# A change to a kernel

A Trainium2 kernel in raw Bass. Each change is traced through the code before it is run; then its result is given, and at the end why.

## The inputs

From the reference program:

~~~python
D_MODEL = 2048
BATCH = 1
SEQ = 256
DEPTH = 1
RET_HEADS = 4
RET_HEAD_DIM = 256
RET_WIDTH = RET_HEADS * RET_HEAD_DIM
RET_CHUNK = 128
RET_ROPE_THETA = 10000.0
MOBA_HEADS = 8
MOBA_HEAD_DIM = 128
MOBA_WIDTH = MOBA_HEADS * MOBA_HEAD_DIM
MOBA_BLOCK = 256
MOBA_TOPK = 3
MOBA_Q_CHUNK = 64
ROPE_THETA = 500000.0
ROT_DIM = MOBA_HEAD_DIM // 4
D_FF = 5632
CONV_WIDTH = 3
EPS = 1e-6
IN_SIZES = (RET_WIDTH, RET_WIDTH, RET_WIDTH, RET_WIDTH,
            MOBA_WIDTH, MOBA_WIDTH, MOBA_WIDTH,
            D_MODEL, D_MODEL)
IN_TOTAL = sum(IN_SIZES)
BRANCH_WIDTH = 1024
N_BRANCH = 3
A_HEADS = 8
A_KV_HEADS = 2
A_HEAD_DIM = 128
A_WIDTH = A_HEADS * A_HEAD_DIM
IDX_HEADS = 16
IDX_DIM = 64
TOPK_MAX = 256
IDX_SCALE = (IDX_DIM ** -0.5) * (IDX_HEADS ** -0.5)
A_SCALE = A_HEAD_DIM ** -0.5
B_HEADS = 8
B_Q_RANK = 512
B_KV_RANK = 256
B_NOPE = 128
B_ROPE = 64
B_QK_DIM = B_NOPE + B_ROPE
B_V = 128
B_WIDTH = B_HEADS * B_V
B_SCALE = B_QK_DIM ** -0.5
ROPE_THETA_2 = 10000.0
def setup_inputs(seed=0):
    out = dict(first_inputs(seed))
    for name, value in second_inputs(seed + 1).items():
        if name != "x":
            out[name + "_2"] = value
    return out
def setup_inputs(seed=0):
    import zlib
    import numpy as np
    out = dict(_drawn_inputs(seed))
    spreads = {}
    factors = {'ret_norm_w': 3.061,
     'conv_b': 6.304,
     'norm_g_2': 5.932,
     'mem_norm_g_2': 8.0,
     'a_q_norm_g_2': 8.0,
     'a_k_norm_g_2': 8.0,
     'b_q_lat_norm_g_2': 8.0,
     'b_kv_lat_norm_g_2': 8.0,
     'b_q_norm_g_2': 8.0,
     'b_k_norm_g_2': 8.0,
     'c_q_norm_g_2': 8.0,
     'c_k_norm_g_2': 8.0}
    for name, (base, spread) in spreads.items():
        noise = np.random.default_rng([zlib.crc32(name.encode()), seed]).standard_normal(out[name].shape)
        drawn = base * np.exp(spread * noise) if base else spread * noise
        out[name] = __import__('jax').numpy.asarray(drawn.astype(out[name].dtype))
    for name, factor in factors.items():
        out[name] = (out[name] * factor).astype(out[name].dtype)
    return out
~~~

## The kernel

This version passes the check below. Parts that the changes do not touch are left out, as marked.

~~~python
from contextlib import ExitStack
import concourse.bass as bass
import numpy as np
from concourse import mybir
F32 = mybir.dt.float32
F32R = mybir.dt.float32r
I32 = mybir.dt.int32
ALU = mybir.AluOpType
ACT = mybir.ActivationFunctionType
AX_X = mybir.AxisListType.X
ds = bass.ds
P = 128
# ... lines 13 to 16 left out
CH = 512
GK = 2
KT = D // P
RING = 4
# ... lines 21 to 26 left out
GD = KT // GK
# ... lines 28 to 36 left out
PHASES = [
# ... lines 38 to 42 left out
    ("merge_a", NCH * (GD + GW), 2 * NCH), ("gates_b", 2 * GD, 2), ("up_b", NCH * GW, NCH), ("out2", NCH * GD, NCH)]
GROUP0, PROD0 = {}, {}
_g = _n = 0
for _name, _groups, _prods in PHASES:
    GROUP0[_name], PROD0[_name] = _g, _n
# ... lines 48 to 101 left out
class At:
    def __init__(self, base, i=0, per=0):
        self.base, self.i, self.per = base, i, per
    def count(self, k=0):
        return self.base + k + self.i * self.per if self.per else self.base + k
    def slot(self, k):
        return (self.base + k) % RING
    def turn(self, k):
        n = (self.base + k) // RING
        return n + self.i * (self.per // RING) if self.per else n
class Chain:
    def __init__(self, wait, sem):
        self.wait, self.sem, self.total, self.k, self.i, self.per = wait, sem, 0, 0, 0, 0
# ... lines 115 to 126 left out
def build(nc, x_in, mem_in, w_stream, params, final_w, pos_pack, constants, out):
    with ExitStack() as ctx:
# ... lines 129 to 138 left out
        KB = 1024
# ... lines 140 to 197 left out
        RAW = sb("RAW", [P, RING, GK, CH], F32, take(16 * KB))
        WH = sb("WH", [P, RING, GK, CH], F32R, take(16 * KB))
        WL = sb("WL", [P, RING, GK, CH], F32R, take(16 * KB))
# ... lines 201 to 233 left out
        hi_split = sem("hi_split")
        lo_split = sem("lo_split")
# ... lines 236 to 344 left out
        def _(sp):
            stream = w_stream.rearrange("g p (k n) -> g p k n", k=GK)
            def load(g, g_index, slot):
                sp.dma_start(RAW[:, slot], stream[g_index].rearrange("g p k n -> (g p) k n")).then_inc(raw_landed[slot], 16)
# ... lines 349 to 356 left out
            with sp.Fori(1, GROUPS // RING) as r:
                for s in range(RING):
                    sp.wait_ge(lo_split, r * RING + (s + 1 - RING))
                    load(None, ds(r * RING + s, 1), s)
            for g in range(GROUPS // RING * RING, GROUPS):
                sp.wait_ge(lo_split, g + 1 - RING)
                load(g, ds(g, 1), g % RING)
        @block.gpsimd
        def _(pool):
            def hold(sem, value):
                pool.wait_ge(sem, value)
                pool.sem_inc(pool_held, 1)
            ch = Chain(hold, pool_chain)
            link = ch.link
            def rstd(n, ready, done_sem, value, ms=MS):
                hold(ready, value)
# ... lines 373 to 378 left out
            def rotate(x1, x2, cos, sin, t1, t2, last_sem):
# ... lines 380 to 383 left out
                link(pool.tensor_tensor(x1, x1, t1, ALU.subtract))
                pool.tensor_tensor(x2, x2, t2, ALU.add).then_inc(last_sem, 1)
            pool.dma_start(CONST[:, P:P + 64], constants[:, P:P + 64]).then_inc(norm_consts, 16)
            hold(norm_consts, 16)
            rstd(2, norm_ms, norm_rstd, 1, XR)
            hold(tables_loaded, 16)
            hold(prod_free, 2 + 4)
            with pool.Fori(0, 4) as i:
                ch.enter(i, 2 * 7)
                for r in range(2):
                    h = i * 2 + r
                    hold(qk_tr, At(MOBA0 + r, i, 2).count(1))
# ... lines 396 to 400 left out
                    hold(prod_free, 2 + 6)
                    pool.tensor_copy(VH[:, r], MQKV[:, :, ds(h * P + 2 * W, P)]).then_inc(v_copied, 1)
            ch.leave(4)
            hold(prod_free, 2 + 6 + 4)
# ... lines 405 to 407 left out
            with pool.Fori(0, 4) as h:
                ch.enter(h, 2 * 5 + 1 + 1)
                H = At(RET0, h, 1)
                hold(qk_tr, H.count(1))
                for a in range(2):
# ... lines 413 to 417 left out
                    link(pool.tensor_tensor(y1, y1, tmp, ALU.subtract))
# ... lines 419 to 425 left out
                hold(o_ms, At(0, h, 1).count(1))
                link(pool.tensor_tensor(MS[:, 0:2], MS[:, 0:2], con("eps")[:, 0:2], ALU.add))
                pool.tensor_tensor(MS[:, 0:2], MS[:, 0:2], con("half")[:, 0:2], ALU.pow).then_inc(o_rstd, 1)
            ch.leave(4)
            hold(head_out, RET0 + 4 + 1)
            hold(pos_loaded, 32)
            with pool.Fori(0, NCH) as i:
                for seg in range(3):
                    hold(dist_used, At(seg + 1, i, 3).count())
                    q = POSB[:, ds(i * 8 + (32 if seg else 0), 8)].unsqueeze(2).broadcast_to([P, 8, P])
                    k = POSB[:, 64 + (P if seg == 2 else 0):64 + (P if seg == 2 else 0) + P].unsqueeze(1).broadcast_to([P, 8, P])
                    pool.tensor_tensor(DI[:], q, k, ALU.subtract).then_inc(dist_ready, 1)
            rstd(2, norm_ms, norm_rstd, 2)
            rstd(2, norm_ms, norm_rstd, 3)
            rstd(2, norm_ms, norm_rstd, 4)
            rstd(2, norm_ms, norm_rstd, 5, MST[:, 0, 0])
            hold(x_stored, 16 * NCH)
            hold(prod_free, 2 + PROD0["a_proj"])
            with pool.Fori(0, 4) as h:
                ch.enter(h, 3)
                hold(qk_tr, At(C0, h, 1).count(1))
                link(pool.tensor_copy(QK[:, 0], PB[:, :, ds(h * 256, 256)]))
                pool.tensor_copy(QK[:, 1], CKV[:, :, ds(h * 256, 256)]).then_inc(qk_raw, 1)
                rstd(4, qk_ms, None, At(0, h, 1).count(1))
                f = QK[:].rearrange("p a t d -> p (a t) d")
                pool.tensor_tensor(f, f, MS[:, 0:4].unsqueeze(2).broadcast_to([P, 4, 256]), ALU.mult).then_inc(qk_fixed, 1)
            ch.leave(4)
            hold(prod_free, 2 + PROD0["b_proj"])
            hold(head_out, C0 + 4 + 1)
            link(pool.tensor_copy(QK[:, 1, :, 0:64], PAC[:, 7, :, IK]))
            pool.tensor_copy(QK[:, 1, :, 64:P], PAC[:, 7, :, IK]).then_inc(idx_fixed, 1)
            with pool.Fori(0, 2) as i:
                for p in range(4):
                    hold(idx_tr, At(1 + p, i, 4).count())
                    src = PAC[:, ds(i + 5, 1), :, p * P:(p + 1) * P].rearrange("p a t d -> p (a t) d")
                    pool.tensor_copy(QK[:, 0, :, 0:P], src).then_inc(idx_fixed, 1)
            def inverse_roots(ms):
                eps, half = [con(n)[:, 0:ms.shape[1] * ms.shape[2]].rearrange("p (t h) -> p t h", t=ms.shape[1])
                             for n in ("eps", "half")]
                link(pool.tensor_tensor(ms, ms, eps, ALU.add))
                link(pool.tensor_tensor(ms, ms, half, ALU.pow))
            hold(lat_ms, 1)
            link(pool.tensor_tensor(MS[:, 0:4], MS[:, 0:4], con("eps")[:, 0:4], ALU.add))
            pool.tensor_tensor(MS[:, 0:4], MS[:, 0:4], con("half")[:, 0:4], ALU.pow).then_inc(lat_rstd, 1)
            hold(a_ms, 1)
            inverse_roots(MST[:, 0])
            inverse_roots(MST[:, 1, :, 0:2])
            with pool.Fori(0, 2) as kv:
                for r in range(4):
                    hold(qk_tr, At(A0 + r, kv, 4).count(1))
                    q = PAC[:, ds(kv, 1), :, r * P:(r + 1) * P].rearrange("p a t d -> p (a t) d")
                    if r == 0:
                        pool.tensor_tensor(QK[:, 1, :, 0:P], PAC[:, 2, :, ds(kv * P, P)],
                                           MST[:, 1, :, ds(kv, 1)].broadcast_to([P, T, P]), ALU.mult)
                    pool.tensor_tensor(QK[:, 0, :, 0:P], q, MST[:, 0, :, ds(kv * 4 + r, 1)].broadcast_to([P, T, P]),
                                       ALU.mult).then_inc(qk_fixed, 1)
            hold(bq_ms, 1)
            hold(rope_ready, 1)
            inverse_roots(MST[:, 0])
            hold(bk_ms, 1)
            link(pool.tensor_tensor(MST[:, 1], MST[:, 1], MS[:, 4:6].unsqueeze(2).broadcast_to([P, T, 8]), ALU.add))
            inverse_roots(MST[:, 1])
            with pool.Fori(0, 4) as i:
                ch.enter(i, 1 + 1 + 5)
                hold(qk_tr, At(B0, i, 1).count(1))
                q_rms, k_rms = [MST[:, a, :, ds(i * 2, 2)].unsqueeze(3) for a in range(2)]
                q = QB[:, :, ds(i * 384, 384)].rearrange("p t (r d) -> p t r d", r=2)
                k = KVB[:, :, ds(i * 512, 512)].rearrange("p t (r d) -> p t r d", r=2)
                pool.tensor_tensor(BN[:, 0].rearrange("p r t d -> p t r d"), q[:, :, :, 0:P],
                                   q_rms.broadcast_to([P, T, 2, P]), ALU.mult)
                pool.tensor_tensor(BR[:, 0], q[:, :, :, P:192], q_rms.broadcast_to([P, T, 2, 64]), ALU.mult)
                pool.tensor_tensor(BN[:, 1].rearrange("p r t d -> p t r d"), k[:, :, :, 0:P],
                                   k_rms.broadcast_to([P, T, 2, P]), ALU.mult)
                link(pool.tensor_tensor(BR[:, 1], PB[:, :, PB_KPE].unsqueeze(2).broadcast_to([P, T, 2, 64]),
                                        k_rms.broadcast_to([P, T, 2, 64]), ALU.mult))
                f = BQK[:, 8:12].rearrange("p (a t) (r d) -> p a (t r) d", a=2, r=2)
                gains = par("brope", 0, 128).rearrange("p (a d) -> p a d", a=2).unsqueeze(2).broadcast_to([P, 2, T * 2, 64])
                link(pool.tensor_tensor(f, f, gains, ALU.mult))
                x = BQK[:, 8:12].rearrange("p n (r d) -> p n r d", r=2)
                cos, sin = [ROPE[:, n].rearrange("p a t d -> p (a t) d").unsqueeze(2).broadcast_to([P, 2 * T, 2, 32]) for n in range(2)]
# ... lines 506 to 511 stand in the diff
                pe.wait_ge(lo_split, g.count(j + 1))
                body(g.slot(j)).then_inc(group_used, 1)
            def rows_product(g, n, j, q, nq, left, cols=CH):
                pair = 2 * (n % 2)
                def body(slot):
                    for kk in range(GK):
                        k = q * GK + kk
                        for t in range(T):
                            hi, lo = left[:, k, 0, t * P:(t + 1) * P], left[:, k, 1, t * P:(t + 1) * P]
                            o = PS[:, pair + t, 0:cols]
                            pe.matmul(o, hi, WH[:, slot, kk, 0:cols], start=k == 0, stop=False)
                            pe.matmul(o, hi, WL[:, slot, kk, 0:cols], start=False, stop=False)
                            ins = pe.matmul(o, lo, WH[:, slot, kk, 0:cols], start=False, stop=k == nq * GK - 1)
                    return ins
                group(g, j, body)
            def product(g, n, j, nq, left, steps=None, before=None, cols=CH):
                pe.wait_ge(prod_free, n.count(1))
                for q in range(nq):
                    if before:
                        before(j + q)
                    rows_product(g, n.base, j + q, q, nq, left, cols)
                    if steps:
                        steps(j + q)
            def products(name, parts, i, steps=None, before=None):
                per = sum(nq for nq, _ in parts)
                j = 0
                for m, (nq, left) in enumerate(parts):
                    g, n = At(GROUP0[name], i, per), At(PROD0[name] + m, i, len(parts))
                    product(g, n, j, nq, left, (lambda p: steps(i, p)) if steps else None, before)
                    j += nq
            def product_loop(name, iters, parts, steps=None, first=0):
                with pe.Fori(first, iters) as i:
                    products(name, parts, i, steps)
            def straight(name, count, nq, left, steps=None, before=None):
                for m in range(count):
                    product(At(GROUP0[name]), At(PROD0[name] + m), m * nq, nq, left, steps, before)
            def transposes(name, src, ks):
                for k in ks:
                    at = TR[name] + k
                    if at >= 4:
                        pe.wait_ge(tr_lo, at - 3)
                    for t in range(T):
                        ins = pe.transpose(PS[:, 4 + at % 4, t * P:(t + 1) * P], src[:, t, k * P:(k + 1) * P], ident)
                    ins.then_inc(tr_done, 1)
            def as_it_arrives(name, src):
                def before(q):
                    for k in pairs_ahead(q):
                        if k % FT == 0:
                            pe.wait_ge(x_first[k // FT], 16)
                    transposes(name, src, pairs_ahead(q))
                    pe.wait_ge(tr_lo, TR[name] + 2 * q + 2)
                return before
            def head_transpose(br, H, parts):
                pe.wait_ge(qk_fixed, H.count(1))
                pe.wait_ge(head_out, H.count(1))
                for a in range(parts):
                    for c, n in enumerate(br["d"]):
                        for t in range(T):
                            ins = pe.transpose(PS[0:n, 4 + a, c * S + t * P:c * S + (t + 1) * P],
                                               QK[:, a, t, c * P:c * P + n], ident)
                ins.then_inc(qk_tr, 1)
            def head_scores(br, H):
                pe.wait_ge(qkt_ready, H.count(1))
                last = len(br["d"]) - 1
                if br is RET:
                    for s, cols in enumerate((slice(0, S), slice(S, CAUS))):
                        for c in range(2):
                            ins = pe.matmul(PS[:, 6, cols], QKT[:, 1, c, s * P:(s + 1) * P], QKT[:, 0, c, s * P:S],
                                            start=c == 0, stop=c == last)
                    ins.then_inc(scores, 1)
                    pe.sem_inc(pt_done, 1)
                    return
                col = 0
                for t in range(T):
                    keys = (t + 1) * P if br["causal"] else S
                    for c, n in enumerate(br["d"]):
                        ins = pe.matmul(PS[:, 6, col:col + keys], QKT[0:n, 0, c, t * P:(t + 1) * P],
                                        QKT[0:n, 1, c, 0:keys], start=c == 0, stop=c == last)
                    col += keys
                ins.then_inc(scores, 1)
# ... lines 592 to 631 left out
            def first_group():
# ... lines 633 to 639 left out
                for kk, t, o in tiles:
                    if t == 0:
                        pe.wait_ge(tr_hi, kk + 1)
                        pe.wait_ge(hi_split if kk else half_split, 1)
                    pe.matmul(o, HT[:, kk, 0, t * P:(t + 1) * P], WH[:, 0, kk, :], start=kk == 0, stop=False)
                pe.wait_ge(tr_lo, GK)
                for kk, t, o in tiles:
                    pe.matmul(o, HT[:, kk, 1, t * P:(t + 1) * P], WH[:, 0, kk, :], start=False, stop=False)
                pe.wait_ge(lo_split, 1)
                for kk, t, o in tiles:
                    ins = pe.matmul(o, HT[:, kk, 0, t * P:(t + 1) * P], WL[:, 0, kk, :], start=False, stop=False)
# ... lines 651 to 717 left out
            def ffn_up(g, u, j, before=None):
                bank = 0 if u.base % 2 else 2
                for q in range(GD):
                    if before:
                        before(q)
                    def body(slot):
                        for kk in range(GK):
                            k = q * GK + kk
                            for t in range(T):
                                hi, lo = HT[:, k, 0, t * P:(t + 1) * P], HT[:, k, 1, t * P:(t + 1) * P]
                                o = PS[:, bank + t, :]
                                pe.matmul(o, hi, WH[:, slot, kk, :], start=k == 0, stop=False)
                                pe.matmul(o, hi, WL[:, slot, kk, :], start=False, stop=False)
                                ins = pe.matmul(o, lo, WH[:, slot, kk, :], start=False, stop=k == KT - 1)
                        return ins
                    group(g, j + q, body)
            def ffn_down(g, j, blk, banks, free):
                for c in range(NCH):
                    free(c)
                    for q in range(2):
                        if c == 0:
                            pe.wait_ge(ffn_lo, blk.count(q + 1))
                        def body(slot):
                            for kk in range(GK):
                                k = q * GK + kk
                                for t in range(T):
                                    hi, lo = ACTT[:, k, 0, t * P:(t + 1) * P], ACTT[:, k, 1, t * P:(t + 1) * P]
                                    o = PS[:, banks[c] + t, :]
                                    pe.matmul(o, hi, WH[:, slot, kk, :], start=k == 0, stop=False)
                                    pe.matmul(o, hi, WL[:, slot, kk, :], start=False, stop=False)
                                    ins = pe.matmul(o, lo, WH[:, slot, kk, :], start=False, stop=k == FT - 1)
# ... lines 749 to 900 left out
            products("gates_b", [(GD, HT)] * 2, 0)
# ... lines 902 to 909 left out
            def last_body(slot):
                for t in range(T):
                    for kk in range(GK):
# ... lines 913 to 915 left out
                        pe.matmul(o, hi, WH[:, slot, kk, :], start=False, stop=False)
                        pe.matmul(o, hi, WL[:, slot, kk, :], start=False, stop=False)
                        ins = pe.matmul(o, lo, WH[:, slot, kk, :], start=False, stop=kk == GK - 1)
# ... lines 919 to 923 left out
        def _(act):
            ch = Chain(act.wait_ge, act_chain)
            link = ch.link
            def split(g, j):
                act.wait_ge(raw_landed[g.slot(j)], g.turn(j) * 16 + 16)
                if g.per or g.base + j >= RING:
                    act.wait_ge(group_used, g.count(j + 1 - RING))
                act.activation(WH[:, g.slot(j)], RAW[:, g.slot(j)], ACT.Copy).then_inc(hi_split, 1)
# ... lines 932 to 1011 left out
            act.dma_start(RAW[:, 0], w_stream.rearrange("g p (k n) -> g p k n", k=GK)[0]).then_inc(raw_landed[0], 16)
# ... lines 1013 to 1021 left out
            act.activation(WH[:, 0, 0], RAW[:, 0, 0], ACT.Copy).then_inc(half_split, 1)
            act.activation(WH[:, 0, 1], RAW[:, 0, 1], ACT.Copy).then_inc(hi_split, 1)
# ... lines 1024 to 1298 left out
            def gates_b(name, chunk, count, steps=None):
# ... lines 1300 to 1309 left out
            gates_b("gates_b0", 0, 1, latent_steps)
# ... lines 1311 to 1342 left out
            gates_b("gates_b1", 1, 1)
# ... lines 1344 to 1371 left out
            gates_b("gates_b", 2, 2)
# ... lines 1373 to 1390 left out
        def _(dve):
            ch = Chain(dve.wait_ge, dve_chain)
            link = ch.link
            def split(g, j):
                dve.wait_ge(hi_split, g.count(j + 1))
                s = g.slot(j)
                dve.tensor_tensor(WL[:, s], RAW[:, s], WH[:, s].bitcast(F32), ALU.subtract).then_inc(lo_split, 1)
# ... lines 1398 to 1414 left out
            def transposed(name, dst, ks, gain):
                for k in ks:
# ... lines 1417 to 1419 left out
                    if gain:
                        ins = dve.scalar_tensor_tensor(out=dst[:, k, 1, :], in0=ps, scalar=par(gain, k), in1=hi,
                                                       op0=ALU.mult, op1=ALU.subtract)
                    else:
                        ins = dve.tensor_tensor(dst[:, k, 1, :], ps, hi, ALU.subtract)
# ... lines 1425 to 1475 left out
            def head_output(br, H, h):
# ... lines 1477 to 1479 left out
                for c in range(nd):
# ... lines 1481 to 1483 left out
                    if br is RET:
                        ins = dve.scalar_tensor_tensor(out=lo, in0=ps, scalar=par("ret", h * nd + c), in1=hi,
                                                       op0=ALU.mult, op1=ALU.subtract)
                    else:
                        ins = dve.tensor_tensor(lo, ps, hi, ALU.subtract)
# ... lines 1489 to 1517 left out
            dve.tensor_tensor(REL[:, 1, :], par("rel", 0, 32), REL[:, 0, :].bitcast(F32), ALU.subtract).then_inc(rel_lo, 1)
# ... lines 1519 to 1644 left out
            for p in range(NCH * GD):
# ... lines 1646 to 1651 left out
                if 20 <= p < 28:
                    for k in (2 * p - 40, 2 * p - 39):
                        dve.wait_ge(mem_hi, k + 1)
                        dve.scalar_tensor_tensor(out=MEMT[:, k, 1, :], in0=MEMX[:, k], scalar=par("mem", k),
                                                 in1=MEMT[:, k, 0, :].bitcast(F32), op0=ALU.mult, op1=ALU.subtract).then_inc(mem_lo, 1)
# ... lines 1657 to 1692 left out
            def block_lo(half, n):
                dve.wait_ge(ffn_hi, half.count(n + 1))
                dve.tensor_tensor(ACTT[:, 2 * n:2 * n + 2, 1, :], FP[:, 2 * n:2 * n + 2], ACTT[:, 2 * n:2 * n + 2, 0, :].bitcast(F32),
                                  ALU.subtract).then_inc(ffn_lo, 1)
# ... lines 1697 to 1804 left out
                    dve.wait_ge(lat_rstd, 1)
                    for t in range(T):
                        dve.tensor_scalar(PB[:, t, 0:512], PB[:, t, 0:512], MS[:, t:t + 1], None, ALU.mult)
                        dve.tensor_scalar(PB[:, t, PB_KV], PAC[:, 7, t, KV_LAT], MS[:, 2 + t:3 + t], None, ALU.mult)
                    dve.tensor_copy(PB[:, :, PB_KPE], PAC[:, 7, :, KPE]).then_inc(lat_rows, 1)
                if p >= TOPK_AT:
                    topk_round(p - TOPK_AT)
            for p in range(GD):
                split(At(GROUP0["gates_b0"]), p + RING)
                if p < 2:
                    topk_round(3 * GD - TOPK_AT + p)
                if p == 2:
                    link(dve.tensor_scalar(left[:, 0:CAUS], left[:, 0:CAUS], TAKEN, -1.0, ALU.is_equal, ALU.add))
                    link(dve.scalar_tensor_tensor(out=SC[:, 0:CAUS], in0=left[:, 0:CAUS], scalar=-NEG, in1=con("mask"),
                                                  op0=ALU.mult, op1=ALU.add))
                if 3 <= p < 6:
                    transposed("lat", LATT, [2 * p - 6, 2 * p - 5], "lat")
                if p in (5, 6):
                    half = BIAS[:, (p - 5) * 4:(p - 4) * 4]
                    dve.tensor_tensor(half, half, SC[:, 0:CAUS].unsqueeze(1).broadcast_to([P, REL_HEADS // 2, CAUS]),
                                      ALU.add).then_inc(sel_ready, 1)
            dve.wait_ge(sel_ready, 2)
            dve.wait_ge(gate_ready, 3)
            def a_step(i, p):
                r = p // 6
                def gate(t):
                    return PAC[:, ds(i + 3, 1), t, r * P:(r + 1) * P].rearrange("p a d -> p (a d)")
                st = head_steps(ASP, At(A0 + r, i, 4), At(12 + r, i, 4), i * 4 + r, gate, (1, 4, 5))
                if p - 6 * r in st:
                    st[p - 6 * r]()
            merge("merge_c", 2, 2, MERGED["merged2"], 4 * 2, a_step)
            for p in range(10):
                split(At(GROUP0["b_up"]), p + RING)
                if p == 6:
                    dve.wait_ge(bq_sq, 1)
                    dve.tensor_reduce(MST[:, 0].rearrange("p t h -> p (t h)"), SQQ[:].rearrange("p t (h d) -> p (t h) d", d=192),
                                      AX_X, ALU.add).then_inc(bq_ms, 1)
            dve.wait_ge(bk_sq, 1)
            dve.tensor_reduce(MST[:, 1].rearrange("p t h -> p (t h)"), SQK[:].rearrange("p t h d -> p (t h) d"),
                              AX_X, ALU.add).then_inc(bk_ms, 1)
            for p in range(GD):
                split(At(GROUP0["gates_b1"]), p + RING)
            dve.wait_ge(gate_ready, 4)
            def pair_turn(H, h):
                if h == 0:
                    dve.wait_ge(qk_fixed, H.count(1))
                a = h // 2
                for b in range(h % 2 * 2, h % 2 * 2 + 2):
                    ins = dve.transpose(BQT[32 * b:32 * b + 32].rearrange("p n (t s) -> p (n t) s", t=T)[:, :, 32 * a:32 * a + 32],
                                        BQK[32 * a:32 * a + 32, :, 32 * b:32 * b + 32])
                if h == 7:
                    ins.then_inc(qk_tr, 1)
            def b_step(i, p):
                H = At(B0, i, 1)
                own, ahead = not (isinstance(i, int) and i == 0), not (isinstance(i, int) and i == NCH - 1)
                if own and p < 2:
                    pair_turn(H, 6 + p)
                if ahead and 7 <= p < 11:
                    for h in ((0, 1), (2,), (3, 4), (5,))[p - 7]:
                        pair_turn(At(B0 + 1, i, 1), h)
                if p == 4:
                    dve.wait_ge(scores, H.count(1))
                    link(dve.scalar_tensor_tensor(out=BSC[:], in0=PS[:, 6:8, 0:CAUS], scalar=192 ** -0.5,
                                                  in1=con("mask").unsqueeze(1).broadcast_to([P, 2, CAUS]), op0=ALU.mult, op1=ALU.add))
                    dve.tensor_reduce(BNM[:, 0], BSC[:, :, 0:P], AX_X, ALU.max, negate=True)
                    dve.tensor_reduce(BNM[:, 1], BSC[:, :, P:CAUS], AX_X, ALU.max, negate=True).then_inc(maxima, 1)
                elif p == 8:
                    dve.wait_ge(probs, H.count(1))
                    link(dve.reciprocal(BRI[:], BRS[:]))
                    dve.wait_ge(pv_done, H.count(1))
                    for r in range(2):
                        for t in range(T):
                            ins = dve.scalar_tensor_tensor(out=BOF[:, r, t], in0=PS[:, 6, r * S + t * P:r * S + (t + 1) * P],
                                                           scalar=BRI[:, t, r:r + 1], in1=PB[:, t, ds((i * 2 + r) * P + PB_Z, P)],
                                                           op0=ALU.mult, op1=ALU.mult)
                    ins.then_inc(o_rows, 1)
                elif p == 10:
                    dve.wait_ge(ot_hi, H.count(1))
                    u = U[2][:, ds(i * 2, 2)]
                    dve.tensor_tensor(u[:, :, 1, :], PS[:, 7, :].rearrange("p (r s) -> p r s", r=2), u[:, :, 0, :].bitcast(F32),
# ... lines 1885 to 1891 stand in the diff
                transposed("merged2", HT, merged_tiles(p), None)
                if p % GW == GW - 1:
                    up_chunk("up_b", MERGED["merged2"], p // GW)
            dve.wait_ge(x_back, 16)
            for p in range(NCH * GD):
                if p + RING < NCH * GD:
                    split(At(GROUP0["out2"]), p + RING)
                if p in (1, 2):
                    transposed("merged2", HT, merged_tiles(NCH * GW + p), None)
                if p == NCH * GD - 1:
                    c, n = NCH - 1, PROD0["out2"] + NCH - 1
                    for t in range(T):
                        dve.wait_ge(group_used if t else half_done, GROUP0["out2"] + p + 1 if t else 1)
                        o = X[:, t, c * CH:(c + 1) * CH]
                        dve.tensor_tensor(o, PS[:, 2 * (n % 2) + t, :], o, ALU.add).then_inc(out_ready, 1)
                elif p % GD == GD - 1:
                    link(residual("out2", p))
                    dve.sem_inc(prod_free, 1)
                    dve.sem_inc(out_ready, 1)
def groups_of(w):
    k, n = w.shape
    return w.reshape(k // (GK * P), GK, P, n // CH, CH).transpose(3, 0, 2, 1, 4).reshape(n // CH, -1, P, GK * CH)
def lay_out(x):
    w_in, w_in2 = x["w_in"][0], x["w_in_2"][0]
    stream = np.empty((GROUPS, P, GK * CH), np.float32)
    at = [0]
    def put(*parts):
        for c in range(len(parts[0])):
            for part in parts:
                stream[at[0]:at[0] + part.shape[1]] = part[c]
                at[0] += part.shape[1]
    def padded(w, n):
        return np.concatenate([w, np.zeros((w.shape[0], n - w.shape[1]), w.dtype)], 1)
    put(groups_of(w_in[:, 4 * W:7 * W]))
    put(groups_of(w_in[:, 0:4 * W]))
    gates = 7 * W
    put(groups_of(w_in[:, gates + D:gates + 2 * D]), groups_of(x["w_moba_up"][0]))
    put(groups_of(w_in[:, gates:gates + D]))
    put(groups_of(x["w_ret_up"][0]))
    put(groups_of(x["w_out"][0]))
    up, down = groups_of(x["w_ffn_up"][0]), x["w_ffn_down"][0]
    mem = groups_of(x["w_mem_kv_2"][0])
    put(mem[0:1])
    for b in range(FB + 1):
        if b < FB:
            put(up[b:b + 1])
            put(up[FB + b:FB + b + 1])
        else:
            put(mem[1:2])
        if b:
            put(groups_of(down[(b - 1) * CH:b * CH]))
    put(mem[2:4])
    put(groups_of(w_in2[:, 5520:7568]))
    put(groups_of(padded(np.concatenate([w_in2[:, 0:3664], w_in2[:, 4176:4496]], 1), 4096)))
    put(groups_of(np.concatenate([w_in2[:, 3664:4176], w_in2[:, 4496:5520]], 1)))
    branch = x["w_branch_2"][0]
    a_gate, b_gate, c_gate = [groups_of(w_in2[:, 7568 + b * D:7568 + (b + 1) * D]) for b in range(3)]
    put(b_gate[0:1])
    put(c_gate, groups_of(branch[2]))
    put(groups_of(x["w_b_uq_2"][0]))
    put(groups_of(x["w_b_ukv_2"][0]))
    put(b_gate[1:2])
    put(a_gate, groups_of(branch[0]))
    put(b_gate[2:4])
    put(groups_of(branch[1]))
    put(groups_of(x["w_out_2"][0]))
    assert at[0] == GROUPS
    pack = np.zeros((P, NPAR), np.float32)
    def par(name, value):
        o, n = PAR[name]
        pack[:, o:o + n] = value
    def columns(v):
        return v.reshape(-1, P).T
    par("attn", columns(x["attn_norm_w"]))
    par("ffn", columns(x["ffn_norm_w"]))
    par("norm2", columns(x["norm_g_2"]))
    par("mem", columns(x["mem_norm_g_2"]))
    par("ret", columns(x["ret_norm_w"]))
    par("aq", columns(x["a_q_norm_g_2"]))
    par("ak", columns(x["a_k_norm_g_2"]))
# ... lines 1972 to 2006 left out
~~~

## The check

Each version is built for the chip and then run in the instruction-level simulator with its race detector on. The run must end, and the outputs must be finite and agree with the reference within bounds. A version can fail by a data race, a semaphore race, a deadlock, NaN or inf, wrong values, a read of memory that it has not written, or a refusal by the build. The simulator fills memory that was never written with NaN and refuses most reads of bytes that still belong to an earlier tile.

## Change 1, to the kernel above

~~~diff
--- before.py
+++ after.py
@@ -506,6 +506,13 @@
                 t1, t2 = [tile[:, 0:256].rearrange("p (n r d) -> p n r d", n=2 * T, r=2) for tile in (JK, BTMP)]
                 rotate(x[:, :, :, 0:32], x[:, :, :, 32:64], cos, sin, t1, t2, qk_fixed)
             ch.leave(4)
+            for p in range(1, 2 * GD, 2):
+                g = At(GROUP0["gates_b"])
+                j = p + RING
+                hold(hi_split, g.count(j + 1))
+                s = g.slot(j)
+                hold(lo_split, g.count(j))
+                pool.tensor_tensor(WL[:, s], RAW[:, s], WH[:, s].bitcast(F32), ALU.subtract).then_inc(lo_split, 1)
         @block.tensor
         def _(pe):
             def group(g, j, body):
@@ -1885,7 +1892,8 @@
                                       ALU.subtract).then_inc(head_out, 1)
             merge("merge_a", NCH, 1, MERGED["merged2"], 2, b_step, apart=True)
             for p in range(2 * GD):
-                split(At(GROUP0["gates_b"]), p + RING)
+                if p % 2 == 0:
+                    split(At(GROUP0["gates_b"]), p + RING)
             dve.wait_ge(prod_free, 2 + PROD0["up_b"])
             for p in range(NCH * GW):
                 split(At(GROUP0["up_b"]), p + RING)
~~~

### Trace

1. The diff, in order.
 - Pool, after `ch.leave(4)`: a new loop `for p in range(1, 2 * GD, 2)`. It holds on `hi_split` and `lo_split`, then computes `WL[:, s]` from `RAW[:, s]` and `WH[:, s]`, with `lo_split` +1. Each `hold` also adds 1 to `pool_held`. It touches SBUF rings only, no PSUM.
 - DVE, gates_b loop: `split(...)` now runs only for even p. The odd `WL` writes and `lo_split` increments leave that engine.

2. Coverage. `KT` = 2048/128 = 16, `GD` = 8, RING = 4, so p runs 0..15. Pool takes p = 1, 3, ..., 15 (j = 5, 7, ..., 19); DVE takes p = 0, 2, ..., 14 (j = 4, 6, ..., 18). Every j from 4 to 19 is split exactly once, 16 increments as before. Call `GROUP0["gates_b"]` B; the At has `per` = 0, so `g.count(j)` = B + j and `g.slot(j)` = (B + j) % 4. Slots and total match the old loop. No increment is missing and no tile stays unwritten.

3. Operand legality. The three operands are SBUF, [P, GK, CH] = 1024 elements per partition, and the Trainium skill bars GPSIMD from PSUM. The op and dtypes are those of DVE's `split`. No buffer is added.

4. Can it hang? Pool j = 5 holds on `hi_split` >= B+6 and `lo_split` >= B+5. ACT's split of group 5 needs `group_used` >= B+2, that is groups B and B+1 used, whose low parts come from the earlier phase. `lo_split` B+5 is reached by DVE's j = 4. Middle: j = 11 needs `lo_split` B+11, supplied by j up to 10. Last: j = 19 needs B+19, supplied by j up to 18. DVE waits directly on nothing of Pool's for an even split, and what stands behind its `hi_split` wait asks only for earlier groups. No cycle appears. The added `pool_held` increments come after all others on Pool; no printed line waits on `pool_held`.

5. Does something keep increments of `lo_split` in group order, now that two engines make them? DVE's wait is `dve.wait_ge(hi_split, g.count(j + 1))` and nothing else. Pool's `hold(lo_split, g.count(j))` makes Pool follow DVE's previous even group at j = 5. The reverse edge, DVE j = 6 after Pool j = 5, needs a wait on `lo_split` or on something behind it. The only candidate is `hi_split` >= B+7. ACT's split of group 6 waits `raw_landed` and `group_used` >= B + 6 + 1 - 4 = B+3. Three used groups, B..B+2, involve only low parts j <= 2. Its RAW load waits `lo_split` >= (B+6)+1-4 = B+3. Neither reaches j = 5. ACT's program order puts the hi split of 5 before that of 6, but says nothing of Pool's subtraction. So DVE j = 6 is unordered with Pool j = 5.

6. What does PE's wait see? `pe.wait_ge(lo_split, g.count(j + 1))` for j = 5 is `lo_split` >= B+6. After j = 4 the value is B+5. The sixth unit may be Pool's j = 5 or DVE's j = 6. In the second case PE reads `WL[:, slot, kk, ...]` of slot (B+5)%4 while Pool is still writing it or has not begun, and the slot still holds group B+1's low part. The skill's GPSIMD page measures a two-input fp32 `tensor_tensor` at about twice the DVE time, so DVE finishing j = 6 first is plausible when both hi parts are ready.

7. Other readers of the count. SP loads group B+9 into RAW slot (B+9)%4 = (B+5)%4 after `lo_split` >= B+6. If DVE's j = 6 supplied that unit, the DMA can overwrite RAW while Pool reads it. Pool's own j = 7 hold, B+7, can also be met by DVE's 4, 6, 8 with j = 5 unfinished: DVE j = 8 needs hi of 8, hence `group_used` >= B+5, which needs PE's group 4 only.

8. Middle and end. For PE j = 11, the wait B+12 can be met by DVE j = 12, whose hi part needs `group_used` B+9 only. At the end, DVE enters the `up_b` loop and splits its p = 0, which is global group B+20, behind `dve.wait_ge(prod_free, 2 + PROD0["up_b"])`. That split requires hi of B+20 and hence `group_used` >= B+17, so PE groups through B+16; Pool's j = 19 remains unordered with it.

9. Does any other wait rescue the order? PE's `group` waits only `lo_split` before `body`; `group_used` counts PE's progress, which itself rests on the ambiguous count. `prod_free` concerns PSUM products. Nothing printed closes step 5.

10. Weighing. Coverage, legality and progress hold. The fault is one semaphore with two unordered incrementers: the wait for B+6 can be met by either increment. The stale `WL` read and the RAW overwrite are consequences of it. The ambiguous wait exists on every schedule, while a data overlap or wrong values need a particular timing. The forecast is that the race detector reports a semaphore race on `lo_split`, early in the gates_b phase; a data race on `WL` or `RAW` is the nearest alternative.

Verdict before the run: it fails with a semaphore race (chance of passing: 4 in 100).

### Result

The version failed with a semaphore race.

~~~text
SemaphoreRace: DVE (I-13420) increments semaphore 105:lo_split from 784 to 785 and is not ordered after SP (I-13610)'s wait for it >= 784, which can be met by Pool (I-828) (incremented it to 784) and also by this update: on hardware the wait may pass after either.
~~~

## Trying a fix

Steps 5 and 7 found it: with B = 778, Pool I-828 is j = 5 (784), DVE I-13420 is j = 6 (785), and SP I-13610 waits for 784 to load group 787. DVE needs the missing reverse wait, at each even split and, by step 8, before `up_b`.

~~~diff
--- before.py
+++ after.py
@@ -1894,5 +1894,7 @@
             for p in range(2 * GD):
                 if p % 2 == 0:
+                    dve.wait_ge(lo_split, GROUP0["gates_b"] + p + RING)
                     split(At(GROUP0["gates_b"]), p + RING)
+            dve.wait_ge(lo_split, GROUP0["up_b"] + RING)
             dve.wait_ge(prod_free, 2 + PROD0["up_b"])
             for p in range(NCH * GW):
~~~

Each even split now waits for B+j and each odd one already does, so the two engines form one chain and every count names one group. The last wait, 794 + 4 = 798, equals B+20, the total after Pool's j = 19. Each wait asks only for earlier groups, so no cycle is expected. The remaining risk is any unprinted reader of `pool_held`; it is small, because the added increments follow all others on Pool. Chance of passing: 90 in 100.

The patched version passed the check.

The run confirms that the two added waits clear the reported race and that `pool_held`'s extra increments do no harm in the check; the patched version was not run on a chip. The patch cures the fault and keeps the odd splits on Pool, but gives up overlap: no two subtractions of the phase run at once. A second semaphore for Pool's splits, waited on by SP and PE, could be another repair if the counts in every wait on `lo_split` were changed to match; it was not tried. Neither wait was tested alone.

## Why change 1 failed

An increment that a wait for at least a count did not count is safe when it is ordered after the wait, or after the increments that the wait counted. The message reports a case that meets neither condition, and the code uses `lo_split` as a running group count. Before the change DVE alone made these increments, in the order of its queue. On a chip, SP could overwrite `RAW` under Pool's read, and PE could read the old `WL`.

The trace in hindsight. Step 5 decided it, and steps 6 and 7 drew the right consequences for `WL` and `RAW`. Step 10's forecast of the kind and the place holds: the first pair that the message names is Pool's first new increment and the DVE split after it. Step 8's end case is real in the code too, since the `prod_free` wait before `up_b` does not cover Pool's j = 19; the patched version closes it. Step 4 left open whether an unprinted line waits on `pool_held`; the patched version keeps those increments, which settles that doubt for the check.

To carry over. When a semaphore that serves as an ordered count gets a second incrementing engine, check the order in both directions between the two engines, including at the hand-over after the loop; a wait on one side alone leaves the count ambiguous, unless something else orders each uncounted increment after the wait that reads the count or after the increments which that wait counted.
